# A change to a kernel

A Trainium2 kernel in raw Bass. Each change is traced through the code before it is run; then its result is given, and at the end why.

## The inputs

From the reference program:

~~~python
D_MODEL = 1024
BATCH = 1
SEQ = 1024
DEPTH = 2
DEC_BATCH = 1
DEC_SEQ = 32
PAST_LEN = 256
CHUNK = 64
Q_BLOCK = 128
N_A_LAYERS = DEPTH // 2
N_B_LAYERS = DEPTH - N_A_LAYERS
ALPHA = (2.0 * DEPTH) ** 0.25
BETA = (8.0 * DEPTH) ** -0.25
LN_EPS = 1e-5
RMS_EPS = 1e-6
GDN_HEADS = 8
GDN_DK = 128
GDN_DV = 128
GDN_CONV = 4
GDN_QK = GDN_HEADS * GDN_DK
GDN_V = GDN_HEADS * GDN_DV
GDN_CONV_CH = 2 * GDN_QK + GDN_V
GDN_PROJ = 2 * GDN_QK + 2 * GDN_V + 2 * GDN_HEADS
MLA_HEADS = 8
MLA_NOPE = 128
MLA_ROPE = 64
MLA_V = 128
MLA_KV_LORA = 256
MLA_Q_LORA = 384
ROPE_THETA = 10000.0
MLA_SCALE = (MLA_NOPE + MLA_ROPE) ** -0.5
D_FF = 2816
FFN_CONV = 3
kernel_name = 'hybrid_gdn_mla_streaming_step'
~~~

The reference program's inputs, by name, type and shape:

~~~text
x_prompt: float32 [1, 1024, 1024]
x_sample: float32 [1, 32, 1024]
c_prompt: float32 [1, 1024]
c_sample: float32 [1, 1024]
state_gdn: float32 [1, 1, 8, 128, 128]
state_gdn_conv: float32 [1, 1, 3, 3072]
state_ffn_conv: float32 [1, 2, 2, 5632]
cache_ckv: float32 [1, 256, 256]
cache_kpe: float32 [1, 256, 64]
ada_w: float32 [4, 1024, 3072]
ada_b: float32 [4, 3072]
ln_g: float32 [4, 1024]
ln_b: float32 [4, 1024]
gdn_w_in: float32 [1, 1024, 4112]
gdn_conv_w: float32 [1, 4, 3072]
gdn_a_log: float32 [1, 8]
gdn_dt_bias: float32 [1, 8]
gdn_norm_g: float32 [1, 128]
gdn_w_out: float32 [1, 1024, 1024]
kv_w_down: float32 [1024, 320]
kv_norm_g: float32 [256]
kv_w_up: float32 [256, 2048]
mla_w_dq: float32 [1, 1024, 384]
mla_q_norm_g: float32 [1, 384]
mla_w_uq: float32 [1, 384, 1536]
mla_w_out: float32 [1, 1024, 1024]
ffn_w_in: float32 [2, 1024, 5632]
ffn_b_in: float32 [2, 5632]
ffn_conv_w: float32 [2, 3, 5632]
ffn_conv_b: float32 [2, 5632]
ffn_w_down: float32 [2, 2816, 1024]
~~~

## The kernel

This version passes the check below. Parts that the changes do not touch are left out, as marked.

~~~python
import math
from contextlib import ExitStack
import concourse.bass as bass
from concourse import mybir
D = 1024
KB = D // 128
SEQ, DEC, PAST = 1024, 32, 256
GAP = 4
SAM = SEQ + GAP
T = SAM + DEC
CHS = [(0, 354), (354, 354), (708, 352)]
NCH = len(CHS)
CW = 354
HEADS = 8
GT = SEQ // 128
CHUNK = 64
QKVB = 24
ZB = 8
FB = 22
GC, FC = 4, 3
DEPTH = 2
ALPHA = (2.0 * DEPTH) ** 0.25
LN_EPS, RMS_EPS = 1e-5, 1e-6
NSUB = 4
ADAM = 24
SLAB = 1024
LEVELS = (2, 4, 8, 16, 32)
NEG = -1e30
S_A = 0
S_WO = S_A + QKVB + ZB + 1
S_F0 = S_WO + KB
NF = 3 * FB
S_KV = S_F0 + NF
S_DQ = S_KV + 3
S_QP = S_DQ + 3
S_HD = S_QP + 2
S_MO = S_HD + HEADS
S_F1 = S_MO + KB
NSLAB = S_F1 + NF
P_ADAB = 0
P_LNG = P_ADAB + NSUB * ADAM
P_LNB = P_LNG + NSUB * KB
P_GCV = P_LNB + NSUB * KB
GPW = GC + GC - 1
P_FFN = P_GCV + QKVB * GPW
FPW = 2 * 7
P_GNG = P_FFN + DEPTH * FB * FPW
P_KVG = P_GNG + 1
P_QG = P_KVG + 2
P_ALOG = P_QG + 3
P_DTB = P_ALOG + 8
NPAR = P_DTB + 8
C_ID, C_ONE, C_CUM, C_SAME, C_IND0, C_IND1, C_NEG, C_SELC, C_ROT, C_MASK = range(10)
NCST = C_MASK + 6
KEYS = T + PAST
NOPE, ROPE, LORA, QLORA = 128, 64, 256, 384
LB, QB = LORA // 128, QLORA // 128
SCALE = (NOPE + ROPE) ** -0.5
SKEYS = KEYS - SAM
KPAD = SAM + 128 * (-(-SKEYS // 128))
KCH = CHS + [(T, PAST)]
THETA = 10000.0
# ... lines 63 to 75 left out
    half = ROPE // 2
# ... lines 77 to 81 left out
def tables():
    import numpy as np
    pos = np.concatenate([np.arange(SEQ), np.zeros(GAP), PAST + np.arange(DEC)]).astype(np.float32)
    inv = (1.0 / (np.float32(THETA) ** (np.arange(0, ROPE, 2, dtype=np.float32) / np.float32(ROPE)))).astype(np.float32)
    ang = (pos[None, :] * np.tile(inv, 4)[:, None]).astype(np.float32)
    cs = np.stack([np.cos(ang), np.sin(ang)], 1).astype(np.float32)
    rows = np.zeros((8, 8, 128), np.float32)
    rows[np.arange(8), np.arange(8)] = 1.0
    m = np.zeros((1, 2, 128), np.float32)
    m[0, 0, :CHUNK] = 1.0
    m[0, 1, CHUNK:] = NEG
    return np.ascontiguousarray(cs), rows, m
def build(nc, xT, cT, ws, wada, par, cst, s0, cs, rows, msk, pckv, pkpe, y, o_gdn, o_gcv, s_gdn, o_fcv, o_ckv, o_kpe):
    fp32, f32r = mybir.dt.float32, mybir.dt.float32r
    ALU, ACT, AX = mybir.AluOpType, mybir.ActivationFunctionType, mybir.AxisListType
    ds = bass.ds
    ctx = ExitStack()
    with ctx:
        here = [(nc.sbuf_base + 31) // 32 * 32]
        def at(name, shape, dt, offset=None):
            n = 4
            for s in shape[1:]:
                n *= s
            n = (n + 31) // 32 * 32
            o = here[0] if offset is None else offset
            if offset is None:
                here[0] += n
            return nc.alloc_sbuf_tensor_at(name, shape, dt, offset=o), o + n
        def sb(name, shape, dt=fp32):
            return at(name, shape, dt)[0]
        sems = {}
        def sem(name):
            sems[name] = ctx.enter_context(nc.semaphore(name))
            return sems[name]
        X = sb("X", [128, KB, T])
        RAW = sb("RAW", [128, 2, SLAB])
        WH = [sb(f"WH{n}", [128, SLAB], f32r) for n in range(2)]
        WL = [sb(f"WL{n}", [128, SLAB], f32r) for n in range(2)]
        PAR = sb("PAR", [128, NPAR])
        CST = sb("CST", [128, NCST, 128])
        ADA = sb("ADA", [128, NSUB, ADAM, 2])
        CT = sb("CT", [128, KB, 2])
        SC = sb("SC", [128, KB, 2])
        EPS = sb("EPS", [128, 2])
        HH_AT = here[0]
        HH = sb("HH", [128, KB, T], f32r)
        HL_AT = here[0]
        HL = sb("HL", [128, KB, T], f32r)
        FREE = here[0]
        ident = CST[:, C_ID, :]
        def r32(n):
            return (n + 31) // 32 * 32
        def phase_memory(start, names):
            out, o = [], start
            for name, shape, dt in names:
                t, o = at(name, shape, dt, o)
                out.append(t)
            assert o <= nc.SBUF_PARTITION_SIZE_BYTES - 64, (names[0][0], o)
            return out
# ... lines 141 to 146 left out
        UB, CV, VV = [U0, U1], [CV0, CV1], [V0, V1]
        AB_AT = (nc.SBUF_PARTITION_SIZE_BYTES - 64 - 4 * (T + 128 - DEC)) // 32 * 32
        AB, = phase_memory(AB_AT, [("AB", [128, T + 128 - DEC], fp32)])
        W8 = [128, HEADS, 128]
        OUTT, = phase_memory(HH_AT, [("OUTT", [128, KB, T], fp32)])
# ... lines 152 to 159 left out
        KQ_AT = HL_AT + 4 * 128 * (QKVB + 18 * HEADS + 2 * HEADS)
        AM = phase_memory(KQ_AT, [("AM0", W8, fp32), ("AM1", W8, fp32)])
        SQ = phase_memory(HL_AT + 4 * 128 * (QKVB + 11 * HEADS), [("SQ0", W8, fp32), ("SQ1", W8, fp32)])
        GX, = phase_memory(HL_AT + 4 * 128 * QKVB, [("GX", [128, 4, GT + 1, HEADS], fp32)])
# ... lines 164 to 166 left out
        LN_AT = FREE + 4 * KB * CW
        SQL, RST = phase_memory((LN_AT + 31) // 32 * 32, [("SQL", [128, KB, CW], fp32), ("RST", [128, CW], fp32)])
        (UF, CF, FT, FH, FL, PSF, TLF) = phase_memory(FREE, [
            ("UF", [128, 2, GAP + T], fp32), ("CF", [128, 2, T], fp32), ("FT", [128, T], fp32),
            ("FH", [128, 2, T], f32r), ("FL", [128, 2, T], f32r), ("PSF", [128, 2, FPW], fp32),
            ("TLF", [128, FB, 2, 2, 2], fp32)])
        LAT_AT = (LN_AT + 31) // 32 * 32 + 32
        CKH, CKL, KPE, QLH, QLL, COSN = phase_memory(LAT_AT, [
            ("CKH", [128, LB, KPAD], f32r), ("CKL", [128, LB, KPAD], f32r), ("KPE", [128, KEYS], fp32),
            ("QLH", [128, QB, T], f32r), ("QLL", [128, QB, T], f32r), ("COSN", [128, 2, T], fp32)])
        CKF, = phase_memory(LAT_AT + 4 * LB * KPAD, [("CKF", [128, LB, KPAD], fp32)])
        QLF, = phase_memory(LAT_AT + 8 * LB * KPAD + r32(4 * KEYS) + r32(4 * QB * T), [("QLF", [128, QB, T], fp32)])
# ... lines 179 to 182 left out
        PR, OH = [PR0, PR1], [OH0, OH1]
        OL, = phase_memory(FREE, [("OL", [128, 2, T], fp32)])
        SQM, RSM = phase_memory(FREE, [("SQM", [128, 2, 3, CW], fp32), ("RSM", [128, 2, CW], fp32)])
        PS = ctx.enter_context(nc.psum_tensor("PS", [128, 8, 512], fp32))
        B_ADA = 6
        scr = nc.dram_tensor("scr", (QKVB + ZB, 128, T), fp32, kind="Internal").ap()
# ... lines 189 to 201 left out
        up_done, up_ev = sem("up_done"), sem("up_ev")
# ... lines 203 to 210 left out
        psf_rdy, uf_ev, cf_ch, cf_rdy, sil_rdy, ft_rdy, fh_rdy, fl_rdy, dn_ps, dn_ev, tlf_rdy = (sem(n) for n in (
            "psf_rdy", "uf_ev", "cf_ch", "cf_rdy", "sil_rdy", "ft_rdy", "fh_rdy", "fl_rdy", "dn_ps", "dn_ev", "tlf_rdy"))
# ... lines 213 to 226 left out
        def need(e, s, count):
            e.wait_ge(s, count + CREDIT.get(s, 0))
            if not isinstance(count, int) and e.engine == mybir.EngineType.Pool:
                e.sem_inc(pool_step, 1)
        CREDIT = {ada_used: 3, up_ev: 6, conv_done: 2, tail_rdy: 2, v_st[0]: 16, v_st[1]: 16, v_done: 2, dn_ev: 2}
        def split_hi(e, n, u):
            need(e, raw_ld[u], (n - u) * 8 + 16)
            need(e, ws_begun, n)
            e.activation(WH[u][:, :], RAW[:, u, :], ACT.Copy).then_inc(hi_done, 1)
        def split_lo(e, n, u):
            need(e, hi_done, n + 1)
            e.tensor_tensor(WL[u][:, :], RAW[:, u, :], WH[u][:, :].bitcast(fp32), ALU.subtract).then_inc(lo_done, 1)
        def three(e, out, w, c, mh, ml, first, last, begins=False):
            mm = e.matmul(out, WH[w][:, c:c + 128], mh, start=first, stop=False)
            if begins:
                mm.then_inc(ws_begun, 1)
            e.matmul(out, WH[w][:, c:c + 128], ml, start=False, stop=False)
            return e.matmul(out, WL[w][:, c:c + 128], mh, start=False, stop=last)
        def dense(e, n, u, g, gu, ready=None, kb=KB, mh=None, ml=None, c=0, begins=True):
            need(e, hi_done, n + 1)
            need(e, lo_done, n + 1)
            for ch, (c0, cw) in enumerate(CHS):
                if ready:
                    ready(ch)
                need(e, up_ev, 3 * (g - 2) + ch + 1)
                for k in range(kb):
                    mm = three(e, PS[:, 3 * gu + ch, 0:cw], u, c + k * 128, (mh or HH)[:, k, c0:c0 + cw],
                               (ml or HL)[:, k, c0:c0 + cw], k == 0, k == kb - 1, begins and ch == 0 and k == 0)
                mm.then_inc(up_done, 1)
        def hin_ready(e, hs):
            def ready(ch):
                need(e, hh_rdy, 3 * hs + ch + 1)
                need(e, hl_rdy, 3 * hs + ch + 1)
            return ready
        def all_of(e, *pairs):
            def ready(ch):
                for s_, n_ in pairs:
                    need(e, s_, n_)
            return ready
        PRO, SAMP = (0, SAM), (SAM, T)
        def pieces(c0, cw):
            out = []
            for st, (a, b) in enumerate((PRO, SAMP)):
                lo, hi = max(a, c0), min(b, c0 + cw)
                if lo < hi:
                    out.append((lo, hi - lo, st))
            return out
        def pe_ada_turn(e, t):
            for u in range(3):
                need(e, ada_ld[u], 16 * t + 16)
                for k in range(KB):
                    mm = e.matmul(PS[:, B_ADA, ds(6 * t + 2 * u, 2)], ADR[:, u, k * 128:(k + 1) * 128], SC[:, k, :],
                                  start=(k == 0), stop=(k == KB - 1))
                mm.then_inc(ada_used, 1)
        def load_ada_turn(e, t):
            for u in range(3):
                need(e, ada_used, 3 * t + u - 2)
                e.dma_start(ADR[:, u, :], wada[ds(3 * t + u, 1), :, :].rearrange("a p n -> p (a n)")).then_inc(ada_ld[u], 16)
        def vec_ada(v, s, upto):
            need(v, ada_used, ADAM * (upto + 1))
            b = PAR[:, P_ADAB + s * ADAM:P_ADAB + (s + 1) * ADAM].unsqueeze(2).to_broadcast([128, ADAM, 2])
            src = PS[:, B_ADA, s * 2 * ADAM:(s + 1) * 2 * ADAM].rearrange("p (m c) -> p m c", c=2)
            v.tensor_tensor(ADA[:, s, :, :], src, b, ALU.add).then_inc(ada_done, 1)
            v.wait_ge(ada_done, 3 * s + 1)
            v.tensor_scalar(ADA[:, s, KB:2 * KB, :], ADA[:, s, KB:2 * KB, :], 1.0, 1.0 / ALPHA, ALU.add, ALU.mult).then_inc(ada_done, 1)
            v.tensor_scalar(ADA[:, s, 2 * KB:, :], ADA[:, s, 2 * KB:, :], 1.0, None, ALU.add).then_inc(ada_done, 1)
            v.wait_ge(ada_done, 3 * s + 3)
        def act_hin_chunk(a, hs):
            def hin(ch):
                c0, cw = CHS[ch]
                a.wait_ge(tmp_rdy, 3 * hs + ch + 1)
                a.activation(HH[:, :, c0:c0 + cw], TB[:, :, 0:cw], ACT.Copy).then_inc(hh_rdy, 1)
            return hin
# ... lines 300 to 318 left out
        def every(hin):
            for ch in range(NCH):
                hin(ch)
        def hist_cols(u):
            w = GAP + DEC
            return UB[u][:, SEQ + GAP - w:GAP + T].rearrange("p (s c) -> p s c", s=2)[:, :, w - (GC - 1):]
        NL = len(LEVELS)
        PROMPT_TILE = (128, CHUNK, 128 // CHUNK, NL)
        SAMPLE_TILE = (DEC, DEC, 1, NL - 1)
        G2 = range(2)
        def con(m, P=128, M=128):
            return CST[0:P, m, 0:M]
        def grp(t, g, P=128):
            return t[0:P, 4 * g:4 * g + 4, :]
        def bank(b, P=128, M=128):
            return PS[0:P, b, :].rearrange("p (h c) -> p h c", h=4)[:, :, 0:M]
        def two(b, P=128):
            return PS[0:P, b:b + 2, :].rearrange("p b (h c) -> p (b h) c", h=4)
        def per_head(t, P, c, n=HEADS):
            return t[0:P, c:c + n].unsqueeze(2).to_broadcast([P, n, 128])
        def tile_start(i):
            return 128 * i if not isinstance(i, int) or i < GT else SAM
        def load_qkv(a, i, P):
            need(a, t1_ps, 6 * i)
            for m in range(3):
                a.dma_start(QKV[:, 8 * m:8 * m + 8, 0:P],
                             scr[8 * m:8 * m + 8, :, ds(tile_start(i), P)].rearrange("b p t -> p b t")).then_inc(qkv_ld, 16)
# ... lines 346 to 390 left out
            def prod(b, g, a, c, s):
                for h in range(4 * g, 4 * g + 4):
                    mm = e.matmul(PS[0:P, b + g, (h % 4) * 128:(h % 4) * 128 + P], a[0:P, h, 0:P], c[0:P, h, 0:P], start=True, stop=True)
                mm.then_inc(s, 1)
# ... lines 395 to 436 left out
        def act_g(a, i, tile, P_next):
# ... lines 438 to 446 left out
            for h in range(HEADS):
                if h % 4 == 0:
                    need(a, gb_ps, 2 * i + h // 4 + 1)
                a.activation(GAM[0:P, h, 0:P], PS[0:P, 6 + h // 4, (h % 4) * 128:(h % 4) * 128 + P], ACT.Exp,
                             bias=GTT[0:P, 8 + h:9 + h]).then_inc(gam_rdy, 1)
            for g in G2:
                need(a, t2_ps, 8 * i + g + 1)
# ... lines 454 to 475 left out
        def vec_g(v, i, tile, S):
# ... lines 477 to 489 left out
            for m in G2:
                need(v, sq_rdy, 2 * i + m + 1)
                v.tensor_reduce(SSQ[0:P, 8 * m:8 * m + 8], SQ[m][0:P, :, :], AX.X, ALU.add).then_inc(ssq_rdy, 1)
            need(v, rsq_rdy, 2 * i + 2)
            for dst, b, c in ((KN, 2, 8), (QN, 0, 0), (VB, 4, None)):
                sc = BETAG[0:P, ds(i, 1), 8:16].rearrange("p a c -> p (a c)").unsqueeze(2).to_broadcast([P, 8, 128]) if c is None else per_head(RSQ, P, c)
                if c is None:
                    need(v, t1_ps, 6 * i + 6)
                v.tensor_tensor(dst[0:P, :, :], two(b, P), sc, ALU.mult).then_inc(nrm_rdy, 1)
            for m in (1, 0):
                for g in G2:
# ... lines 501 to 504 left out
            for b in range(4):
                need(v, kk_ps, 4 * i + b + 1)
                v.tensor_tensor(AQ[0:P, 2 * b:2 * b + 2, :, 0:P],
                                PS[0:P, b, :].rearrange("p (h c) -> p h c", h=2)[:, :, 0:2 * P].rearrange("p h (x c) -> p h x c", x=2),
                                GAM[0:P, 2 * b:2 * b + 2, 0:P].unsqueeze(2).to_broadcast([P, 2, 2, P]), ALU.mult).then_inc(aq_rdy, 1)
            need(v, am_rdy, 6 * i + 1)
            for g in G2:
# ... lines 512 to 522 left out
            for c in range(nch):
                for g in G2:
                    need(v, oo_ps, 4 * i + 2 * c + g + 1)
                    need(v, sd_rdy, 4 * i + 2 * c + g + 1)
                    v.tensor_tensor(grp(S, g), grp(SD, g), PS[:, 4 + g, :].rearrange("p (h c) -> p h c", h=4), ALU.add).then_inc(s_rdy, 1)
        def pool_g(p, i, tile, S):
            P, C, nch, nl = tile
# ... lines 530 to 532 left out
            need(p, ssq_rdy, 2 * i + 2)
            p.tensor_scalar(SSQ[0:P, :], SSQ[0:P, :], RMS_EPS, None, ALU.add).then_inc(rs_ch, 1)
            need(p, rs_ch, 2 * i + 1)
            p.tensor_tensor(RSQ[0:P, :], SSQ[0:P, :], EXPO[0:P, :], ALU.pow).then_inc(rs_ch, 1)
            need(p, rs_ch, 2 * i + 2)
            p.tensor_scalar(RSQ[0:P, 0:8], RSQ[0:P, 0:8], 128 ** -0.5, None, ALU.mult).then_inc(rsq_rdy, 1)
            need(p, ee_rdy, i + 1)
            p.tensor_tensor(BG[0:P, :], BETAG[0:P, ds(i, 1), 8:16].rearrange("p a c -> p (a c)"), EE[0:P, 0:8], ALU.mult).then_inc(rsq_rdy, 1)
            need(p, nrm_rdy, 3 * i + 3)
            need(p, rsq_rdy, 2 * i + 2)
            beta = BETAG[0:P, ds(i, 1), 8:16].rearrange("p a c -> p (a c)").unsqueeze(2).to_broadcast([P, 8, 128])
            for dst, src, sc in ((KBT, KN, beta), (QE, QN, per_head(EE, P, 0)), (KBE, KN, per_head(BG, P, 0)), (KD, KN, per_head(EE, P, 8))):
                p.tensor_tensor(dst[0:P, :, :], src[0:P, :, :], sc, ALU.mult).then_inc(mix_rdy, 1)
            need(p, aq_rdy, 4 * i + 4)
            for n in range(nl + 1):
                if n >= 2:
                    need(p, pp_ps, 10 * i + 2 * (n - 1))
                p.tensor_tensor(AM[n % 2][0:P, :, 0:P], AQ[0:P, :, 0, 0:P],
                                con(C_MASK + n, P, P).unsqueeze(1).to_broadcast([P, 8, P]), ALU.mult).then_inc(am_rdy, 1)
            for c in range(nch):
                for g in G2:
                    need(p, s_rdy, 4 * i + 2 * c)
                    p.tensor_tensor(grp(SD, g), grp(S, g), EGL[:, 8 * c + 4 * g:8 * c + 4 * g + 4].unsqueeze(2).to_broadcast([128, 4, 128]),
                                    ALU.mult).then_inc(sd_rdy, 1)
        G_WO = QKVB + ZB + 1
        OUTS_G = 48
        def act_gate(a):
# ... lines 560 to 568 left out
            for ch, (c0, cw) in enumerate(CHS):
                ins = a.activation(RS8[:, c0:c0 + cw], PS[0:8, ch, 0:cw], ACT.Sqrt, scale=1.0 / 128, bias=EPS[0:8, 1:2])
            ins.then_inc(sqc_rdy, 1)
            for h in range(HEADS):
                if h >= 2:
# ... lines 574 to 581 left out
        def pe_gate(e):
# ... lines 583 to 590 left out
            for h in range(HEADS):
                for ch, (c0, cw) in enumerate(CHS):
                    if 3 * h + ch >= 5:
                        e.wait_ge(rb_ev, 3 * h + ch - 4)
                    e.matmul(PS[:, 3 + (3 * h + ch) % 5, 0:cw], ROWS[:, h, :], RS8[:, c0:c0 + cw], start=True, stop=True).then_inc(rb_ps, 1)
        def vec_gate(v):
            v.wait_ge(sqc_rdy, HEADS + 1)
            v.reciprocal(RS8[:, :], RS8[:, :]).then_inc(rs_rdy, 1)
            for h in range(HEADS):
# ... lines 600 to 602 left out
                for ch, (c0, cw) in enumerate(CHS):
                    v.wait_ge(rb_ps, 3 * h + ch + 1)
                    v.tensor_tensor(OG[:, h % 2, c0:c0 + cw], OUTT[:, h, c0:c0 + cw], PS[:, 3 + (3 * h + ch) % 5, 0:cw], ALU.mult).then_inc(rb_ev, 1)
                v.wait_ge(rb_ev, 3 * h + 3)
                v.wait_ge(z_ld[h % 2], 16 * (h // 2) + 16)
                v.scalar_tensor_tensor(OG[:, h % 2, :], OG[:, h % 2, :], PAR[:, P_GNG:P_GNG + 1], ZL[:, h % 2, :],
                                       ALU.mult, ALU.mult).then_inc(og_rdy, 1)
        def pool_gate(p):
            for h in range(HEADS):
                p.wait_ge(oh_rdy, h + 1)
                p.tensor_tensor(HL[:, h, :], OG[:, h % 2, :], HH[:, h, :].bitcast(fp32), ALU.subtract).then_inc(ol_rdy, 1)
        def act_split_run(a, n0, n):
            for q in range(n):
                split_hi(a, n0 + q, (n0 + q) % 2)
        def pool_split_run(p, n0, n):
            for q in range(n):
                split_lo(p, n0 + q, (n0 + q) % 2)
        def pe_proj(e, n0, g0, ready):
            for m in range(KB):
                dense(e, n0 + m, (n0 + m) % 2, g0 + m, (g0 + m) % 2, ready if m == 0 else None)
        def vec_proj(v, s, g0):
            for m in range(KB):
                for ch, (c0, cw) in enumerate(CHS):
                    need(v, up_done, 3 * (g0 + m) + ch + 1)
                    for a, w, st in pieces(c0, cw):
                        ins = v.scalar_tensor_tensor(X[:, m, a:a + w], PS[:, 3 * ((g0 + m) % 2) + ch, a - c0:a - c0 + w],
                                                     ADA[:, s, 2 * KB + m, st:st + 1], X[:, m, a:a + w], ALU.mult, ALU.add)
                    ins.then_inc(up_ev, 1)
        def pe_ln(e, q, ready):
            ready(e)
            for ch, (c0, cw) in enumerate(CHS):
                for b in range(KB):
                    mm = e.matmul(PS[:, ch, 0:cw], con(C_ONE), X[:, b, c0:c0 + cw], start=(b == 0), stop=(b == KB - 1))
                mm.then_inc(mean_ps, 1)
            for ch, (c0, cw) in enumerate(CHS):
                e.wait_ge(lsq_rdy, 3 * q + ch + 1)
                for b in range(KB):
                    mm = e.matmul(PS[:, 3 + ch, 0:cw], con(C_ONE), SQL[:, b, 0:cw], start=(b == 0), stop=(b == KB - 1))
                mm.then_inc(var_ps, 1)
        def act_ln(a, q, hin):
# ... lines 643 to 647 left out
            for ch, (c0, cw) in enumerate(CHS):
                a.wait_ge(var_ps, 3 * q + ch + 1)
                if ch:
                    a.wait_ge(nrl_rdy, 3 * q + ch)
                a.activation(RST[:, 0:cw], PS[:, 3 + ch, 0:cw], ACT.Sqrt, scale=1.0 / D, bias=EPS[:, 0:1]).then_inc(std_rdy, 1)
                a.wait_ge(nrl_rdy, 3 * q + ch + 1)
                for b in range(KB):
                    ins = a.activation(X[:, b, c0:c0 + cw], TB[:, b, 0:cw], ACT.Identity,
                                       scale=PAR[:, P_LNG + KB * q + b:P_LNG + KB * q + b + 1],
                                       bias=PAR[:, P_LNB + KB * q + b:P_LNB + KB * q + b + 1])
                ins.then_inc(x_rdy, 1)
                hin(ch)
        def vec_ln(v, q, ready, hin):
            ready(v)
            for ch, (c0, cw) in enumerate(CHS):
                v.wait_ge(mean_ps, 3 * q + ch + 1)
                v.scalar_tensor_tensor(X[:, :, c0:c0 + cw], PS[:, ch, 0:cw].unsqueeze(1).to_broadcast([128, KB, cw]), -1.0 / D,
                                       X[:, :, c0:c0 + cw], ALU.mult, ALU.add).then_inc(cen_rdy, 1)
            for ch, (c0, cw) in enumerate(CHS):
                v.wait_ge(std_rdy, 3 * q + ch + 1)
# ... lines 668 to 670 left out
                v.tensor_tensor(TB[:, :, 0:cw], X[:, :, c0:c0 + cw], RST[:, 0:cw].unsqueeze(1).to_broadcast([128, KB, cw]),
                                ALU.mult).then_inc(nrl_rdy, 1)
                v.wait_ge(x_rdy, 3 * q + ch + 1)
                hin(ch)
        NP = FB // 2
        def slab_of(n0, j, f, half):
            at = n0 + 6 * j - 2
            return at + (half if f == 0 else 4 + half)
        def up_index(j, f, half):
            return 4 * j + 2 * f + half
        def pe_ffn(e, l, n0, g0, hs):
            d0, x0 = l * 3 * KB * NP, l * FB
            def up(j, f, n, ready=None):
                for half in range(2):
                    u = (n0 + half) % 2
                    g = g0 + up_index(j, f, half)
                    dense(e, n + half, u, g, half, ready if half == 0 else None)
            def down(j, n):
                for m in range(KB):
                    if m % 4 == 0:
                        need(e, hi_done, n + m // 4 + 1)
                        need(e, lo_done, n + m // 4 + 1)
                    if m == 0:
                        need(e, fh_rdy, x0 + 2 * j + 2)
                        need(e, fl_rdy, x0 + 2 * j + 2)
                    u = (n0 + m // 4) % 2
                    for ch, (c0, cw) in enumerate(CHS):
                        k = 3 * m + ch
                        need(e, dn_ev, d0 + 3 * KB * j + k - 1)
                        for f in range(2):
                            mm = three(e, PS[:, 6 + k % 2, 0:cw], u, f * 512 + (m % 4) * 128, FH[:, f, c0:c0 + cw],
                                       FL[:, f, c0:c0 + cw], f == 0, f == 1, m % 4 == 0 and ch == 0 and f == 0)
                        mm.then_inc(dn_ps, 1)
            up(0, 0, n0, hin_ready(e, hs))
            up(0, 1, n0 + 2)
            with e.Fori(1, NP) as j:
                n = n0 + 4 + 6 * (j - 1)
                up(j, 0, n)
                down(j - 1, n + 2)
                up(j, 1, n + 4)
            down(NP - 1, n0 + 6 * NP - 2)
        def act_ffn(a, l, n0, g0):
            x0 = l * FB
            def one(j, f, n):
                x = x0 + 2 * j + f
                for half in range(2):
                    g = g0 + up_index(j, f, half)
                    split_hi(a, n + half + 1, (n0 + half + 1) % 2)
                    if half == 0:
                        need(a, cf_rdy, x)
                        need(a, tlf_rdy, x)
                        need(a, psf_rdy, x + 1)
                    bias = PSF[:, f, 7 * half:7 * half + 1]
                    for ch, (c0, cw) in enumerate(CHS):
                        need(a, up_done, 3 * g + ch + 1)
                        src = PS[:, 3 * half + ch, :]
                        if c0 + cw <= SEQ:
                            a.activation(UF[:, half, GAP + c0:GAP + c0 + cw], src[:, 0:cw], ACT.Identity, bias=bias).then_inc(up_ev, 1)
                        else:
                            a.activation(UF[:, half, GAP + c0:GAP + SEQ], src[:, 0:SEQ - c0], ACT.Identity, bias=bias)
                            a.activation(UF[:, half, GAP + SAM:GAP + T], src[:, SAM - c0:T - c0], ACT.Identity, bias=bias).then_inc(up_ev, 1)
                need(a, cf_rdy, x + 1)
                a.activation(CF[:, 0, :], CF[:, 0, :], ACT.Silu, bias=PSF[:, f, 4:5]).then_inc(sil_rdy, 1)
            def upper(j, f):
                need(a, ft_rdy, x0 + 2 * j + f + 1)
                need(a, dn_ps, l * 3 * KB * NP + 3 * KB * j)
                a.activation(FH[:, f, :], FT[:, :], ACT.Copy).then_inc(fh_rdy, 1)
            for f in range(2):
                one(0, f, n0 + 2 * f)
                upper(0, f)
            with a.Fori(1, NP) as j:
                n = n0 + 4 + 6 * (j - 1)
                one(j, 0, n)
                split_hi(a, n + 3, (n0 + 1) % 2)
                split_hi(a, n + 4, n0 % 2)
                upper(j, 0)
                one(j, 1, n + 4)
                upper(j, 1)
            split_hi(a, n0 + 6 * NP - 1, (n0 + 1) % 2)
        def pool_ffn(p, l, n0, g0, hs):
            x0 = l * FB
            def params(j, f):
                x = x0 + 2 * j + f
                need(p, cf_rdy, x)
                need(p, ft_rdy, x)
                p.tensor_copy(PSF[:, f, :], PAR[:, ds(P_FFN + FPW * (l * FB + 2 * j + f), FPW)])
                ins = p.tensor_copy(UF[:, :, GAP + SAM - (FC - 1):GAP + SAM],
                                    PAR[:, ds(P_FFN + FPW * (l * FB + 2 * j + f), FPW)].rearrange("p (x c) -> p x c", x=2)[:, :, 5:7])
                ins.then_inc(psf_rdy, 1)
            def one(j, f, n):
                x = x0 + 2 * j + f
                for half in range(2):
                    split_lo(p, n + half + 1, (n0 + half + 1) % 2)
                need(p, up_ev, 3 * (g0 + up_index(j, f, 1)) + 3)
                w = GAP + DEC
                for half in range(2):
                    src = UF[:, half, SEQ + GAP - w:GAP + T].rearrange("p (s c) -> p s c", s=2)[:, :, w - (FC - 1):]
                    ins = p.tensor_copy(TLF[:, ds(2 * j + f, 1), half, :, :].rearrange("p a s c -> p (a s) c"), src)
                ins.then_inc(tlf_rdy, 1)
            need(p, hl_rdy, 3 * hs + 3)
            p.memset(UF[:, :, 0:GAP], 0.0)
            p.memset(UF[:, :, GAP + SEQ:GAP + SAM - (FC - 1)], 0.0)
            params(0, 0)
            one(0, 0, n0)
            params(0, 1)
            one(0, 1, n0 + 2)
            with p.Fori(1, NP) as j:
                n = n0 + 4 + 6 * (j - 1)
                params(j, 0)
                one(j, 0, n)
                split_lo(p, n + 3, (n0 + 1) % 2)
                params(j, 1)
                split_lo(p, n + 4, n0 % 2)
                one(j, 1, n + 4)
            split_lo(p, n0 + 6 * NP - 1, (n0 + 1) % 2)
        def vec_ffn(v, l, s, g0):
            x0, d0 = l * FB, l * 3 * KB * NP
            def conv(j, f):
                x = x0 + 2 * j + f
                need(v, psf_rdy, x + 1)
                need(v, up_ev, 3 * (g0 + up_index(j, f, 1)) + 3)
                need(v, ft_rdy, x)
                for half in range(2):
                    src = lambda t: UF[:, half, GAP - (FC - 1) + t:GAP - (FC - 1) + t + T]
                    w = lambda t: PSF[:, f, 7 * half + 1 + t:7 * half + 2 + t]
                    v.tensor_scalar(CF[:, half, :], src(0), w(0), None, ALU.mult).then_inc(cf_ch, 1)
                for t in (1, 2):
                    for half in range(2):
                        src = lambda t: UF[:, half, GAP - (FC - 1) + t:GAP - (FC - 1) + t + T]
                        w = lambda t: PSF[:, f, 7 * half + 1 + t:7 * half + 2 + t]
                        v.wait_ge(cf_ch, 5 * x + 2 * (t - 1) + half + 1)
                        ins = v.scalar_tensor_tensor(CF[:, half, :], src(t), w(t), CF[:, half, :], ALU.mult, ALU.add)
                        ins.then_inc(cf_rdy if (t, half) == (2, 1) else cf_ch, 1)
            def gate(j, f):
                x = x0 + 2 * j + f
                need(v, sil_rdy, x + 1)
                need(v, cf_rdy, x + 1)
                need(v, fl_rdy, x)
                need(v, fh_rdy, x)
                v.scalar_tensor_tensor(FT[:, :], CF[:, 1, :], PSF[:, f, 11:12], CF[:, 0, :], ALU.add, ALU.mult).then_inc(ft_rdy, 1)
            def lower(j, f):
                x = x0 + 2 * j + f
                need(v, fh_rdy, x + 1)
                need(v, ft_rdy, x + 1)
                v.tensor_tensor(FL[:, f, :], FT[:, :], FH[:, f, :].bitcast(fp32), ALU.subtract).then_inc(fl_rdy, 1)
            def mix(j):
                for m in range(KB):
                    for ch, (c0, cw) in enumerate(CHS):
                        k = 3 * m + ch
                        need(v, dn_ps, d0 + 3 * KB * j + k + 1)
                        for a, w, st in pieces(c0, cw):
                            ins = v.scalar_tensor_tensor(X[:, m, a:a + w], PS[:, 6 + k % 2, a - c0:a - c0 + w],
                                                         ADA[:, s, 2 * KB + m, st:st + 1], X[:, m, a:a + w], ALU.mult, ALU.add)
                        ins.then_inc(dn_ev, 1)
            def one(j, f):
                conv(j, f)
                gate(j, f)
                lower(j, f)
            one(0, 0)
            one(0, 1)
            with v.Fori(1, NP) as j:
                conv(j, 0)
                gate(j, 0)
                mix(j - 1)
                lower(j, 0)
                one(j, 1)
            mix(NP - 1)
        def no_hin(ch):
            pass
        def mixed_up(g0):
            return lambda e: need(e, up_ev, 3 * (g0 + KB))
        def mixed_down(l):
            return lambda e: need(e, dn_ev, (l + 1) * 3 * KB * NP)
        G_F0 = G_WO + KB
        G_M = G_F0 + 2 * FB
        G_Q, G_P = G_M + LB + 1, G_M + LB + 1 + QB
        G_MO = G_P + HEADS // 2
        G_F1 = G_MO + KB
        def all_here(e, *pairs):
            for s_, n_ in pairs:
                need(e, s_, n_)
        def act_rms(a, r, buf, nb, g):
            need(a, up_ev, 3 * g)
            def square(ch):
                c0, cw = CHS[ch]
                if ch == 2:
                    a.wait_ge(msum_ps, 3 * r + 1)
                a.activation(SQM[:, ch % 2, 0:nb, 0:cw], buf[:, :, c0:c0 + cw], ACT.Square).then_inc(msq_rdy, 1)
            def root(ch):
                c0, cw = CHS[ch]
                a.wait_ge(msum_ps, 3 * r + ch + 1)
                if ch == 2:
                    a.wait_ge(mnrm_rdy, 3 * r + 1)
                a.activation(RSM[:, ch % 2, 0:cw], PS[:, 6 + ch % 2, 0:cw], ACT.Sqrt, scale=1.0 / (128 * nb), bias=EPS[:, 1:2]).then_inc(mstd_rdy, 1)
            square(0)
            square(1)
# ... lines 867 to 870 left out
        def pe_rms(e, r, nb):
            for ch, (c0, cw) in enumerate(CHS):
                e.wait_ge(msq_rdy, 3 * r + ch + 1)
                e.wait_ge(rot_ev, 3 * r)
                if ch == 2:
                    e.wait_ge(mstd_rdy, 3 * r + 1)
                for b in range(nb):
                    mm = e.matmul(PS[:, 6 + ch % 2, 0:cw], con(C_ONE), SQM[:, ch % 2, b, 0:cw], start=(b == 0), stop=(b == nb - 1))
                mm.then_inc(msum_ps, 1)
        def vec_rms(v, r, buf, nb, gain):
            for ch, (c0, cw) in enumerate(CHS):
                v.wait_ge(mstd_rdy, 3 * r + ch + 1)
                v.reciprocal(RSM[:, ch % 2, 0:cw], RSM[:, ch % 2, 0:cw]).then_inc(mrc_rdy, 1)
                v.wait_ge(mrc_rdy, 3 * r + ch + 1)
                for b in range(nb):
                    ins = v.scalar_tensor_tensor(buf[:, b, c0:c0 + cw], buf[:, b, c0:c0 + cw], PAR[:, gain + b:gain + b + 1],
                                                 RSM[:, ch % 2, 0:cw], ALU.mult, ALU.mult)
                ins.then_inc(mnrm_rdy, 1)
        def pe_rope(e, z, buf, g):
            for ch, (c0, cw) in enumerate(CHS):
                need(e, up_ev, 3 * g + ch + 1)
                e.wait_ge(mstd_rdy, 3 if z == 0 else 6)
                if 3 * z + ch >= 2:
                    e.wait_ge(rot_ev, 3 * z + ch - 1)
                e.matmul(PS[:, 6 + (3 * z + ch) % 2, 0:cw], con(C_ROT), buf[:, c0:c0 + cw], start=True, stop=True).then_inc(rot_ps, 1)
        def vec_rope(v, z, buf, tmp):
            for ch, (c0, cw) in enumerate(CHS):
                n = 3 * z + ch + 1
                v.wait_ge(rot_ps, n)
                if z == 0:
                    v.wait_ge(kv_ld, 48)
                v.tensor_tensor(tmp[:, c0:c0 + cw], PS[:, 6 + (3 * z + ch) % 2, 0:cw], COSN[:, 1, c0:c0 + cw], ALU.mult).then_inc(rot_ev, 1)
                v.tensor_tensor(buf[:, c0:c0 + cw], buf[:, c0:c0 + cw], COSN[:, 0, c0:c0 + cw], ALU.mult).then_inc(rot_ch, 1)
                v.wait_ge(rot_ev, n)
                v.wait_ge(rot_ch, n)
                v.tensor_tensor(buf[:, c0:c0 + cw], buf[:, c0:c0 + cw], tmp[:, c0:c0 + cw], ALU.add).then_inc(rope_rdy, 1)
        def act_evac(a, g, out):
            for ch, (c0, cw) in enumerate(CHS):
                need(a, up_done, 3 * g + ch + 1)
                a.activation(out[:, c0:c0 + cw], PS[:, 3 * (g % 2) + ch, 0:cw], ACT.Copy).then_inc(up_ev, 1)
        QTILES = [(128 * t, 128, 0, 128 * (t + 1)) for t in range(GT)] + [(SAM, DEC, SAM, SKEYS)]
        NQ = GT + 1
        BIG = [t for t in range(NQ) if QTILES[t][3] > 512]
        def nbig(t):
            return len([x for x in BIG if x < t])
        def key_blocks(t):
            q0, P, k0, nk = QTILES[t]
            first = 0 if t < GT else GT
            return [(first + m, min(128, nk - 128 * m)) for m in range(-(-nk // 128))]
        def scores(t):
            q0, P, k0, nk = QTILES[t]
            return PS[0:P, 2 * (t % 2):2 * (t % 2) + 2, :].rearrange("p b c -> p (b c)")[:, 0:nk]
        V_TILES = [128 * t for t in range(GT)] + [SAM + 128 * m for m in range((KPAD - SAM) // 128)]
        V_BANK = (7, 0, 1)
# ... lines 925 to 988 left out
        def act_head(a, i, u):
# ... lines 990 to 998 left out
            def weights(t):
                q0, P, k0, nk = QTILES[t]
                all_here(a, (mx_rdy, 2 * (NQ * h + t) + 2))
                if t >= 2:
                    all_here(a, (pt_ps, NQ * h + t - 1), (pu_ps, len(BIG) * h + nbig(t - 1)))
                a.activation(PR[t % 2][0:P, 0:nk], scores(t), ACT.Exp, scale=SCALE, bias=SMX[0:P, 1, t:t + 1],
                             accum_out=SMX[0:P, 2, t:t + 1]).then_inc(ex_rdy, 1)
            weights(0)
            weights(1)
            for t in range(NQ):
# ... lines 1009 to 1015 left out
                for m, kw in rest:
                    ins = a.activation(PT[0:kw, m, 0:P], PS[0:kw, 4, m * 128:m * 128 + P], ACT.Copy)
                ins.then_inc(pt_ev, 1)
                if t + 2 < NQ:
                    weights(t + 2)
# ... lines 1021 to 1026 left out
        def vec_head(v, i, u):
# ... lines 1028 to 1031 left out
            def top(t):
                q0, P, k0, nk = QTILES[t]
                x = NQ * h + t
                all_here(v, (sc_ps, x + 1))
                v.tensor_reduce(SMX[0:P, 0, t:t + 1], scores(t), AX.X, ALU.max).then_inc(mx_rdy, 1)
                all_here(v, (mx_rdy, 2 * x + 1))
                v.tensor_scalar(SMX[0:P, 1, t:t + 1], SMX[0:P, 0, t:t + 1], -SCALE, None, ALU.mult).then_inc(mx_rdy, 1)
            top(0)
            top(1)
            for t in range(NQ):
# ... lines 1042 to 1045 left out
                all_here(v, (mrc_rdy, 6 + x + 1))
                v.tensor_scalar(PR[t % 2][0:P, 0:nk], PR[t % 2][0:P, 0:nk], SMX[0:P, 3, t:t + 1], None, ALU.mult).then_inc(nm_rdy, 1)
                if t in BIG:
                    all_here(v, (pu_ps, len(BIG) * h + nbig(t) + 1), (ov_ps, x))
# ... lines 1050 to 1053 left out
        def pool_head(p, i, u):
            h = 2 * i + u
            if u == 0:
                all_here(p, (sc_ps, NQ * h))
                p.tensor_copy(QPC[:, :], QPE[:, ds(i, 1), :].rearrange("p a c -> p (a c)")).then_inc(qc_rdy, 1)
            split_lo(p, S_HD + h + 1, (S_HD + u + 1) % 2)
# ... lines 1060 to 1087 left out
        def act_rest(a):
# ... lines 1089 to 1092 left out
            split_hi(a, S_KV, S_KV % 2)
            a.wait_ge(tlf_rdy, FB)
            a.dma_start(o_fcv[0], TLF[:, :, :, :, :]).then_inc(out_done, 16)
            a.wait_ge(out_done, 64)
# ... lines 1097 to 1185 left out
        def final_outputs(sp):
            sp.wait_ge(x_rdy, 12)
            sp.dma_start(y, X[:, :, :]).then_inc(out_done, 16)
            sp.wait_ge(out_done, 128)
# ... lines 1190 to 1196 left out
            def load(n, u, wait=True):
                if wait:
                    need(sp, hi_done, n - 1)
                    need(sp, lo_done, n - 1)
                sp.dma_start(RAW[:, u, :], ws[ds(n, 1), :, :].rearrange("a p n -> p (a n)")).then_inc(raw_ld[u], 16)
# ... lines 1202 to 1373 left out
            def body(i, z, ready=None):
                for u in range(2):
                    dense(pe, 2 * i + u, u, 2 * i + u, u, ready if u == 0 else None)
                    if not z:
                        pe_ada_turn(pe, 2 * i + u + ADAM // 3)
# ... lines 1379 to 1393 left out
_INS = ["xT", "cT", "ws", "wada", "par", "cst", "s0", "cs", "rows", "msk", "pckv", "pkpe"]
_OUTS = [("y", (128, KB, T)), ("o_gdn", (128, HEADS, 128)), ("o_gcv", (128, QKVB, 2, GC - 1)), ("s_gdn", (128, HEADS, 128)),
         ("o_fcv", (DEPTH, 128, FB, 2, 2, 2)), ("o_ckv", (128, LB, T)), ("o_kpe", (ROPE, T))]
def pack(i):
    import numpy as np
    f = lambda a: np.asarray(a, np.float32) if a.dtype != np.float32 else a
    A = {k: np.asarray(v) for k, v in i.items()}
# ... lines 1401 to 1406 left out
    def cols(w):
        k, m = w.shape
        return w.reshape(k // 128, 128, m // 128, 128).transpose(2, 1, 0, 3).reshape(m // 128, 128, k)
    def put(n, s):
        ws[n:n + s.shape[0], :, :s.shape[2]] = s
# ... lines 1412 to 1458 left out
def unpack(r):
    import numpy as np
    tok = lambda a: a.transpose(2, 1, 0).reshape(a.shape[2], -1)
    y = tok(r["y"])
    g = r["o_gcv"].transpose(2, 3, 1, 0).reshape(2, 1, 1, GC - 1, -1)
    f = r["o_fcv"].transpose(4, 0, 5, 3, 2, 1).reshape(2, 1, DEPTH, FC - 1, -1)
    ckv, kpe = tok(r["o_ckv"]), r["o_kpe"].T
    return (y[None, :SEQ], y[None, SAM:], r["o_gdn"].transpose(1, 0, 2)[None, None], g[0], f[0], ckv[None, :SEQ], kpe[None, :SEQ],
            r["s_gdn"].transpose(1, 0, 2)[None, None], g[1], f[1], ckv[None, SAM:], kpe[None, SAM:])
def kernel(**inputs):
    import numpy as np
    import concourse.bacc as bacc
    from concourse.bass_utils import run_bass_kernel_spmd
    arrays = pack(inputs)
    nc = bacc.Bacc("TRN2", target_bir_lowering=False, num_devices=1)
    args = [nc.dram_tensor(n, arrays[n].shape, mybir.dt.float32, kind="ExternalInput").ap() for n in _INS]
    args += [nc.dram_tensor(n, s, mybir.dt.float32, kind="ExternalOutput").ap() for n, s in _OUTS]
    build(nc, *args)
    r = run_bass_kernel_spmd(nc, [arrays], core_ids=[0]).results[0]
    return unpack(r)
~~~

## The check

Each version is built for the chip and then run in the instruction-level simulator with its race detector on. The run must end, and the outputs must be finite and agree with the reference within bounds. A version can fail by a data race, a semaphore race, a deadlock, NaN or inf, wrong values, a read of memory that it has not written, or a refusal by the build. The simulator fills memory that was never written with NaN and refuses most reads of bytes that still belong to an earlier tile.

## Change 1, to the kernel above

~~~diff
--- before.py
+++ after.py
@@ -711,42 +711,66 @@
             down(NP - 1, n0 + 6 * NP - 2)
         def act_ffn(a, l, n0, g0):
             x0 = l * FB
-            def one(j, f, n):
+            def copy_out(j, f, half):
                 x = x0 + 2 * j + f
-                for half in range(2):
-                    g = g0 + up_index(j, f, half)
-                    split_hi(a, n + half + 1, (n0 + half + 1) % 2)
-                    if half == 0:
-                        need(a, cf_rdy, x)
-                        need(a, tlf_rdy, x)
-                        need(a, psf_rdy, x + 1)
-                    bias = PSF[:, f, 7 * half:7 * half + 1]
-                    for ch, (c0, cw) in enumerate(CHS):
-                        need(a, up_done, 3 * g + ch + 1)
-                        src = PS[:, 3 * half + ch, :]
-                        if c0 + cw <= SEQ:
-                            a.activation(UF[:, half, GAP + c0:GAP + c0 + cw], src[:, 0:cw], ACT.Identity, bias=bias).then_inc(up_ev, 1)
-                        else:
-                            a.activation(UF[:, half, GAP + c0:GAP + SEQ], src[:, 0:SEQ - c0], ACT.Identity, bias=bias)
-                            a.activation(UF[:, half, GAP + SAM:GAP + T], src[:, SAM - c0:T - c0], ACT.Identity, bias=bias).then_inc(up_ev, 1)
-                need(a, cf_rdy, x + 1)
+                g = g0 + up_index(j, f, half)
+                if half == 0:
+                    need(a, cf_rdy, x)
+                    need(a, tlf_rdy, x)
+                    need(a, psf_rdy, x + 1)
+                bias = PSF[:, f, 7 * half:7 * half + 1]
+                for ch, (c0, cw) in enumerate(CHS):
+                    need(a, up_done, 3 * g + ch + 1)
+                    src = PS[:, 3 * half + ch, :]
+                    if c0 + cw <= SEQ:
+                        a.activation(UF[:, half, GAP + c0:GAP + c0 + cw], src[:, 0:cw], ACT.Identity, bias=bias).then_inc(up_ev, 1)
+                    else:
+                        a.activation(UF[:, half, GAP + c0:GAP + SEQ], src[:, 0:SEQ - c0], ACT.Identity, bias=bias)
+                        a.activation(UF[:, half, GAP + SAM:GAP + T], src[:, SAM - c0:T - c0], ACT.Identity, bias=bias).then_inc(up_ev, 1)
+            def silu(j, f):
+                need(a, cf_rdy, x0 + 2 * j + f + 1)
                 a.activation(CF[:, 0, :], CF[:, 0, :], ACT.Silu, bias=PSF[:, f, 4:5]).then_inc(sil_rdy, 1)
             def upper(j, f):
                 need(a, ft_rdy, x0 + 2 * j + f + 1)
                 need(a, dn_ps, l * 3 * KB * NP + 3 * KB * j)
                 a.activation(FH[:, f, :], FT[:, :], ACT.Copy).then_inc(fh_rdy, 1)
-            for f in range(2):
-                one(0, f, n0 + 2 * f)
-                upper(0, f)
-            with a.Fori(1, NP) as j:
+            def split(n, k):
+                split_hi(a, n + k, (n0 + k) % 2)
+            split(n0, 1)
+            copy_out(0, 0, 0)
+            split(n0, 2)
+            copy_out(0, 0, 1)
+            split(n0, 3)
+            silu(0, 0)
+            upper(0, 0)
+            copy_out(0, 1, 0)
+            split(n0, 4)
+            copy_out(0, 1, 1)
+            split(n0, 5)
+            silu(0, 1)
+            upper(0, 1)
+            def pair(j, last):
                 n = n0 + 4 + 6 * (j - 1)
-                one(j, 0, n)
-                split_hi(a, n + 3, (n0 + 1) % 2)
-                split_hi(a, n + 4, n0 % 2)
+                copy_out(j, 0, 0)
+                split(n, 2)
+                copy_out(j, 0, 1)
+                split(n, 3)
+                split(n, 4)
+                silu(j, 0)
                 upper(j, 0)
-                one(j, 1, n + 4)
+                split(n, 5)
+                copy_out(j, 1, 0)
+                split(n, 6)
+                copy_out(j, 1, 1)
+                if not last:
+                    split(n, 7)
+                silu(j, 1)
                 upper(j, 1)
-            split_hi(a, n0 + 6 * NP - 1, (n0 + 1) % 2)
+                if last:
+                    split(n, 7)
+            with a.Fori(1, NP - 1) as j:
+                pair(j, False)
+            pair(NP - 1, True)
         def pool_ffn(p, l, n0, g0, hs):
             x0 = l * FB
             def params(j, f):
@@ -757,32 +781,39 @@
                 ins = p.tensor_copy(UF[:, :, GAP + SAM - (FC - 1):GAP + SAM],
                                     PAR[:, ds(P_FFN + FPW * (l * FB + 2 * j + f), FPW)].rearrange("p (x c) -> p x c", x=2)[:, :, 5:7])
                 ins.then_inc(psf_rdy, 1)
-            def one(j, f, n):
-                x = x0 + 2 * j + f
-                for half in range(2):
-                    split_lo(p, n + half + 1, (n0 + half + 1) % 2)
+            def tails(j, f):
                 need(p, up_ev, 3 * (g0 + up_index(j, f, 1)) + 3)
                 w = GAP + DEC
                 for half in range(2):
                     src = UF[:, half, SEQ + GAP - w:GAP + T].rearrange("p (s c) -> p s c", s=2)[:, :, w - (FC - 1):]
                     ins = p.tensor_copy(TLF[:, ds(2 * j + f, 1), half, :, :].rearrange("p a s c -> p (a s) c"), src)
                 ins.then_inc(tlf_rdy, 1)
+            def split(n, k):
+                split_lo(p, n + k, (n0 + k) % 2)
             need(p, hl_rdy, 3 * hs + 3)
             p.memset(UF[:, :, 0:GAP], 0.0)
             p.memset(UF[:, :, GAP + SEQ:GAP + SAM - (FC - 1)], 0.0)
             params(0, 0)
-            one(0, 0, n0)
+            split(n0, 1)
+            split(n0, 2)
+            tails(0, 0)
+            split(n0, 3)
             params(0, 1)
-            one(0, 1, n0 + 2)
+            split(n0, 4)
+            tails(0, 1)
+            split(n0, 5)
             with p.Fori(1, NP) as j:
                 n = n0 + 4 + 6 * (j - 1)
                 params(j, 0)
-                one(j, 0, n)
-                split_lo(p, n + 3, (n0 + 1) % 2)
+                split(n, 2)
+                tails(j, 0)
+                split(n, 3)
+                split(n, 4)
                 params(j, 1)
-                split_lo(p, n + 4, n0 % 2)
-                one(j, 1, n + 4)
-            split_lo(p, n0 + 6 * NP - 1, (n0 + 1) % 2)
+                split(n, 5)
+                split(n, 6)
+                tails(j, 1)
+                split(n, 7)
         def vec_ffn(v, l, s, g0):
             x0, d0 = l * FB, l * 3 * KB * NP
             def conv(j, f):
@@ -790,17 +821,17 @@
                 need(v, psf_rdy, x + 1)
                 need(v, up_ev, 3 * (g0 + up_index(j, f, 1)) + 3)
                 need(v, ft_rdy, x)
-                for half in range(2):
-                    src = lambda t: UF[:, half, GAP - (FC - 1) + t:GAP - (FC - 1) + t + T]
-                    w = lambda t: PSF[:, f, 7 * half + 1 + t:7 * half + 2 + t]
-                    v.tensor_scalar(CF[:, half, :], src(0), w(0), None, ALU.mult).then_inc(cf_ch, 1)
-                for t in (1, 2):
+                for t in range(FC):
                     for half in range(2):
-                        src = lambda t: UF[:, half, GAP - (FC - 1) + t:GAP - (FC - 1) + t + T]
-                        w = lambda t: PSF[:, f, 7 * half + 1 + t:7 * half + 2 + t]
-                        v.wait_ge(cf_ch, 5 * x + 2 * (t - 1) + half + 1)
-                        ins = v.scalar_tensor_tensor(CF[:, half, :], src(t), w(t), CF[:, half, :], ALU.mult, ALU.add)
+                        src = UF[:, half, GAP - (FC - 1) + t:GAP - (FC - 1) + t + T]
+                        w = PSF[:, f, 7 * half + 1 + t:7 * half + 2 + t]
+                        if t == 0:
+                            ins = v.tensor_scalar(CF[:, half, :], src, w, None, ALU.mult)
+                        else:
+                            v.wait_ge(cf_ch, 5 * x + 2 * (t - 1) + half + 1)
+                            ins = v.scalar_tensor_tensor(CF[:, half, :], src, w, CF[:, half, :], ALU.mult, ALU.add)
                         ins.then_inc(cf_rdy if (t, half) == (2, 1) else cf_ch, 1)
+                        yield
             def gate(j, f):
                 x = x0 + 2 * j + f
                 need(v, sil_rdy, x + 1)
@@ -813,7 +844,7 @@
                 need(v, fh_rdy, x + 1)
                 need(v, ft_rdy, x + 1)
                 v.tensor_tensor(FL[:, f, :], FT[:, :], FH[:, f, :].bitcast(fp32), ALU.subtract).then_inc(fl_rdy, 1)
-            def mix(j):
+            def mix(j, steps=iter(())):
                 for m in range(KB):
                     for ch, (c0, cw) in enumerate(CHS):
                         k = 3 * m + ch
@@ -822,16 +853,22 @@
                             ins = v.scalar_tensor_tensor(X[:, m, a:a + w], PS[:, 6 + k % 2, a - c0:a - c0 + w],
                                                          ADA[:, s, 2 * KB + m, st:st + 1], X[:, m, a:a + w], ALU.mult, ALU.add)
                         ins.then_inc(dn_ev, 1)
+                        if k % 4 == 1:
+                            next(steps, None)
+                for _ in steps:
+                    pass
+            def every_step(steps):
+                for _ in steps:
+                    pass
             def one(j, f):
-                conv(j, f)
+                every_step(conv(j, f))
                 gate(j, f)
                 lower(j, f)
             one(0, 0)
             one(0, 1)
             with v.Fori(1, NP) as j:
-                conv(j, 0)
+                mix(j - 1, conv(j, 0))
                 gate(j, 0)
-                mix(j - 1)
                 lower(j, 0)
                 one(j, 1)
             mix(NP - 1)
~~~

### Trace

1. Hunks in order.
- `act_ffn`: `one` is split into `copy_out` (PS banks 0-5 to UF, `up_ev`), `silu` (CF, `sil_rdy`) and `split`. Weight splits (RAW to WH, `hi_done`) move relative to copies and silu. The loop becomes `Fori(1, NP - 1)` plus an unrolled `pair(NP - 1, True)`.
- `pool_ffn`: `one` becomes `tails` (UF to TLF, `tlf_rdy`) with `split` (WL, `lo_done`) placed around it.
- `vec_ffn` conv: now a generator of six steps over `FC`; `cf_ch`, `cf_rdy`, CF.
- `mix`: takes `steps` and advances one when `k % 4 == 1`.
- Vector loop: `mix(j - 1, conv(j, 0))` precedes `gate(j, 0)`; every other conv goes through `every_step`.

2. Is each slab still split exactly once and in order? The old ACT order was n0+1..n0+4, then n+1..n+6 per trip, then n0+65. The new order is n0+1..n0+5, then n+2..n+7 with n = n0+4+6(j-1). At j=1 this is n0+6..n0+11; at j=5, n=n0+28, it is n0+30..n0+35; at j=10, n=n0+58, it is n0+60..n0+65. `6*NP-1` is 65. Pool has the same list. The buffer `(n0 + k) % 2` is right because n-n0 is even. The sequence is complete.

3. Can ACT's earlier splits starve? `split_hi` of slab s needs `ws_begun` at s, so slab s-1 must have begun. Prologue:
- Slab n0+1 needs n0 begun, and PE's first `up` does that.
- Slab n0+2 needs n0+1 begun. PE needs hi and lo for n0+1, and both engines give them first.
- Slab n0+3 precedes `silu(0, 0)` and needs n0+2 begun. PE needs `up_ev` of g0, which `copy_out(0, 0, 0)` gave, and lo of n0+2, which Pool does before `tails(0, 0)`.
- Slab n0+4 needs n0+3 begun. Lo of n0+3 comes before `params(0, 1)`, and g0+1 is evacuated.
- Slab n0+5 precedes `silu(0, 1)` and needs n0+4 begun, the first slab of `up(1, 0)`. Pool splits n0+4 before `tails(0, 1)`, and g0+2 is evacuated.

The prologue does not block.

4. Steady trip j=1, n=n0+4. PE uses n, n+1 for up, n+2, n+3 for `down(0)`, and n+4, n+5 for up.
- `split(n, 2)` needs n+1 begun; g0+3 was copied out and slab n+1 was split as n0+5.
- `split(n, 3)` needs n+2 begun. `down(0)` needs `fh_rdy` and `fl_rdy` at x0+2, finished by `lower(0, 1)`, and lo of n+2, which Pool does after `params(1, 0)`, whose waits are `cf_rdy` and `ft_rdy` at x0+2.
- `split(n, 4)`, now before `silu(1, 0)`, needs n+3 begun, which is `m == 4`, k=12. That needs `dn_ev` progress from Vector, so Vector must not wait for ACT's silu there.

5. Vector in that interval: `mix(0, conv(1, 0))` does k=0, k=1, then enters conv. Its first step waits for `psf_rdy` x+1, `up_ev` of both halves and `ft_rdy` x. ACT issues `copy_out(1, 0, 1)` before `split(n, 3)`, and its bank was filled by PE before `down(0)`. No conv step waits on `sil_rdy`. Vector therefore drains banks 6 and 7, PE reaches k=12 using slab n+3 (hi from `split(n, 3)`, lo from Pool after `tails(1, 0)`), and `split(n, 4)` clears. The possible cycle is open.

6. Second half of the trip: `split(n, 5)` follows `upper(1, 0)` and needs n+4 begun. PE needs lo of n+4, which Pool does before `params(1, 1)`, and g0+4 evacuated. `split(n, 6)` needs n+5 begun, using lo of n+5, which Pool does after `params(1, 1)`; that waits on `cf_rdy` and `ft_rdy` at x0+3, the latter produced by Vector once `silu(1, 0)` ran. `split(n, 7)` before `silu(1, 1)` needs n+6, the next trip's first up slab, which asks nothing of silu.

7. Is the last trip different? At j=10, slab n+6 = n0+64 belongs to `down(10)`, which needs `fh_rdy` at x0+22, that is `upper(10, 1)`. A split of n+7 before silu would cycle. `if last:` places it after `upper`. The loop covers j=1..9 and the tail is j=10, so NP=11 is covered. ACT's different trip count matters to no semaphore: totals are unchanged.

8. Loads: SP loads slab s after `hi_done` and `lo_done` at s-1, meaning slab s-2 was split. For ACT's `split(n, 4)` Pool must have done n+2; for `split(n, 7)`, n+5; for n0+5, n0+3. All precede any Pool wait on the later silu. RAW reuse keeps both guards.

9. WH and WL overwrite: `ws_begun` rises with completion of slab s-1's first matmul. The Trainium skill's TensorE page says matmuls start and complete in program order, so slab s-2's reads are over. Pool writes WL only after `hi_done` s+1, inheriting that order.

10. Conv generator counts: per x, t=0 gives two `cf_ch`, t=1 two, t=2 half 0 one, and (2, 1) gives `cf_rdy`: five. Waits at t=1 are 5x+1 and 5x+2; at t=2, 5x+3 and 5x+4. Each names the producer of that half's CF, so no same-engine read-after-write is left unguarded, which the Trainium skill's Vector page requires. Steps fire at k=1, 5, 9, 13, 17, 21: exactly six, the last issuing `cf_rdy`. The final `for _ in steps` only exhausts it. The default empty iterator is harmless for `mix(NP - 1)`.

11. UF, CF and PSF hazards: `copy_out` half 0 waits for `cf_rdy` x, `tlf_rdy` x and `psf_rdy` x+1, so previous conv and tail reads ended. Half 1 follows on the same queue. Conv waits for `ft_rdy` x before overwriting CF, so the earlier gate has read it. Silu waits for `cf_rdy` x+1, and Vector then only mixes X until gate, which waits for `sil_rdy`. `params` keeps both its waits. Pool's reordered `tails` still waits on `up_ev` of half 1, and TLF reads prompt columns, not the two history columns `params` writes.

12. FH, FL, FT: `upper(j, 0)` waits for `dn_ps` d0+24j, all of `down(j-1)`. `lower(j, 0)` follows `mix(j - 1)`, whose last wait is that same count, so FL is free. Gate now comes after mix, but its `fl_rdy` and `fh_rdy` waits stand. Nothing else writes FT.

13. Banks and X: PE writes bank 6+k%2 after `dn_ev` k-1 (credit 2 covers both sides), so group k-2 was read. Conv steps touch only SBUF. A chunk of X updated in `mix(j-1)` is read again only after `dn_ps` of the next down, and PE's own `dn_ev` waits lie behind that. No new operand or shape appears; the SBUF layout is untouched.

14. Boundaries: slab n0's split and whatever precedes FFN are partly left out, but ACT and Pool enter and leave with the same counts and the same final split as before. Waits with integer counts in the unrolled pair are plain `need` calls.

15. Weighing: no fault was found. The riskiest change is ACT's `split(n, 4)` ahead of `silu(j, 0)`, which depends on Vector mixing half of `down(j-1)`; it is closed by conv waiting for `up_ev`, issued earlier by `copy_out(j, 0, 1)`, and never for `sil_rdy`. The twin risk, the last `split(n, 7)`, is closed by `if last:`. The forecast is a pass.

Verdict before the run: it passes the check (chance of passing: 92 in 100).

### Result

The version passed the check.

## Why change 1 passed

A near version deadlocked:

~~~text
DeadlockException: Deadlock detected!
simulate(): machine quiescent with 7 timeline(s) still parked — deadlock:
  Core 0: ACT waits for PE, PE waits for ACT.
  The program has branches, so an instruction said to be still to come may never run.
  Core 0: ACT is stuck at I-1103 (Activation, kernel.py:235): ws_begun (Sem107) is 105 and must be >= 106. PE I-8000 (Matmult, kernel.py:240) would add 1, but comes 1 instruction after I-7999, where PE is stuck; 31 more instructions would add to it.
[cut]
~~~

From that version to this one:

~~~diff
--- before.py
+++ after.py
@@ -750,5 +750,5 @@
             silu(0, 1)
             upper(0, 1)
-            with a.Fori(1, NP) as j:
+            def pair(j, last):
                 n = n0 + 4 + 6 * (j - 1)
                 copy_out(j, 0, 0)
@@ -763,7 +763,13 @@
                 split(n, 6)
                 copy_out(j, 1, 1)
-                split(n, 7)
+                if not last:
+                    split(n, 7)
                 silu(j, 1)
                 upper(j, 1)
+                if last:
+                    split(n, 7)
+            with a.Fori(1, NP - 1) as j:
+                pair(j, False)
+            pair(NP - 1, True)
         def pool_ffn(p, l, n0, g0, hs):
             x0 = l * FB
~~~

ACT now splits weight slabs before `silu`, and each `split_hi` waits at `need(e, ws_begun, n)` until PE has begun the slab before. Slab `split(n, 7)` needs slab n+6 begun. In trips 1 to 9 that slab belongs to the next trip's first `up`, which needs no later silu.

In trip 10, n = n0+58, so n+6 = n0+64 is the first slab of `down(NP - 1, ...)`. PE holds it at `need(e, fh_rdy, x0 + 2 * j + 2)`, which only `upper(10, 1)` satisfies, and `upper` comes after `silu(10, 1)`. The guard `if last:` puts that split behind `upper`.

The near version kept the split first in all ten trips. Its message fits layer 0: n0 = S_F0 = 41, so `split(n, 7)` is slab 106, and `ws_begun` stood at 105 where 106 was required, so slab 105 = n0+64 had not begun. ACT waits for PE and PE for ACT; PE's wait is likely `fh_rdy`, which the message does not name.

The deciding rule comes from the code and the message: a wait must not precede, on its own queue, the instruction that the awaited engine needs before it can make the awaited increment.

Another early split, `split(n, 4)`, needs `down(j-1)` at k=12. It is safe because Vector's interleaved conv steps wait on `up_ev`, already issued by `copy_out(j, 0, 1)`, never on `sil_rdy`.

The trace in hindsight. The forecast was right. Step 7 decided it: it found the cycle that the near version shows and the `if last:` that removes it. Steps 4 and 5 closed the Vector-side risk.

Step 11 is false at "TLF reads prompt columns". With w = 36 the source starts at column 992, so it reads UF columns 1026 and 1027 (prompt) and 1062 and 1063 (sample). The conclusion stands, because `params` writes columns 1030 and 1031.

The slab lists, the five `cf_ch` per x and the six steps at k = 1, 5, 9, 13, 17, 21 recount correctly. The pass settles the doubts on deadlock and races in the simulator; the chip was not run. Step 14 leans partly on left-out code around the FFN.

To carry over. When a software-pipelined loop moves a slab split ahead of the work that follows it, check the last trip separately: the next slab there may belong to a stage that waits for the very instruction now queued behind the split.
